# A change to a kernel

A Trainium2 kernel in raw Bass. Each change is traced through the code before it is run; then its result is given, and at the end why.

## The inputs

From the reference program:

~~~python
D_MODEL = 1024
BATCH = 1
SEQ = 128
DEPTH = 2
DEC_BATCH = 1
DEC_SEQ = 256
PAST_LEN = 128
GRID_W = 64
N_MIXERS = 2
N_DIFF = (DEPTH + 1) // 2
N_MLA = DEPTH // 2
N_MOD = 9
D_FF = 2816
DIFF_HEADS = 8
DIFF_HD = 64
DIFF_VD = 2 * DIFF_HD
MLA_HEADS = 16
MLA_NOPE = 64
MLA_ROPE = 32
MLA_QK = MLA_NOPE + MLA_ROPE
MLA_VD = 64
Q_RANK = 768
KV_RANK = 256
ROPE_THETA = 10000.0
EPS = 1e-6
Q_BLOCK = 128
DIFF_SCALE = DIFF_HD ** -0.5
MLA_SCALE = MLA_QK ** -0.5
kernel_name = "diffmla_macaron_adaln_prefix_step"
~~~

The reference program's inputs, by name, type and shape:

~~~text
x_prompt: float32 [1, 128, 1024]
x_sample: float32 [1, 256, 1024]
c: float32 [1, 1024]
cache_diff_k: float32 [1, 1, 128, 8, 2, 64]
cache_diff_v: float32 [1, 1, 128, 8, 128]
cache_mla_ckv: float32 [1, 1, 128, 256]
cache_mla_kpe: float32 [1, 1, 128, 32]
c_ctx: float32 [1024]
w_mod: float32 [2, 1024, 9216]
b_mod: float32 [2, 9216]
norm_g: float32 [2, 3, 1024]
ffn_w_in: float32 [2, 2, 1024, 5632]
ffn_w_out: float32 [2, 2, 2816, 1024]
diff_w_qkv: float32 [1, 1024, 3072]
diff_q_norm: float32 [1, 64]
diff_k_norm: float32 [1, 64]
diff_lambda: float32 [1, 4, 64]
diff_subln: float32 [1, 128]
diff_w_o: float32 [1, 1024, 1024]
mla_w_down: float32 [1, 1024, 1056]
mla_q_a_norm: float32 [1, 768]
mla_kv_a_norm: float32 [1, 256]
mla_w_q_up: float32 [1, 768, 1536]
mla_w_kv_up: float32 [1, 256, 2048]
mla_q_norm: float32 [1, 96]
mla_k_norm: float32 [1, 96]
mla_w_o: float32 [1, 1024, 1024]
~~~

## The kernel

This version passes the check below. Parts that the changes do not touch are left out, as marked.

~~~python
import math
from contextlib import ExitStack
import concourse.bass as bass
from concourse import mybir
import numpy as np
F32 = mybir.dt.float32
F32R = mybir.dt.float32r
ALU = mybir.AluOpType
ACT = mybir.ActivationFunctionType
AX = mybir.AxisListType
D = 1024
FF = 2816
P = 128
KD = D // P
KF = FF // P
T = 384
LAT = slice(0, 256)
CTX = slice(256, 384)
SEGS = ((0, CTX), (1, LAT))
NB = T // P
EPS = 1e-6
DEPTH = 2
DIFF_HEADS, DIFF_HD, DIFF_VD = 8, 64, 128
MLA_HEADS, NOPE, ROPE, MLA_VD = 16, 64, 32, 64
QK = NOPE + ROPE
Q_RANK, KV_RANK = 768, 256
DIFF_SCALE = DIFF_HD ** -0.5
MLA_SCALE = QK ** -0.5
LAM_INIT = 0.8 - 0.6 * math.exp(-0.3 * 0)
ROW = 512
_ORDER = [("in", 0, KF, 16 * P), ("out", 0, 2 * KD, 11 * P), ("qkv", 0, 12, 4 * ROW), ("wo", 0, 4, 16 * P),
# ... lines 32 to 34 left out
PHASE = {}
# ... lines 36 to 39 left out
PANELS = _n
START = 2
H_START = 4
MODS = DEPTH * 9 * KD
FIRST_MODS = 2 * KD
MOD_PLAN = {("in", 0): 4, ("out", 0): 2, ("in", 1): 2, ("out", 1): 4, ("in", 2): 2, ("out", 2): 4}
MODS_OF = {}
# ... lines 47 to 51 left out
def build_step(nc, d, o):
    ctx = ExitStack()
    with ctx:
        def sem(name):
            return ctx.enter_context(nc.semaphore(name))
        def sb(name, shape, dt=F32, where=ctx):
            return where.enter_context(nc.sbuf_tensor(name, shape, dt))
        x = sb("x", [P, KD, T])
        h_hi = sb("h_hi", [P, KD, T], F32R)
        h_lo = sb("h_lo", [P, KD, T], F32R)
# ... lines 62 to 64 left out
        hf = sb("hf", [P, 4, T])
# ... lines 66 to 73 left out
        modc = sb("modc", [P, DEPTH * 72, 2])
# ... lines 75 to 104 left out
        cond = sb("cond", [P, 2, D], where=early)
        ffn = ExitStack()
        wm = sb("wm", [P, 4, D], where=ffn)
        mod_prod = sb("mod_prod", [P, D], where=ffn)
        with ExitStack() as part:
            wm_first = sb("wm_first", [P, FIRST_MODS, D], where=part)
# ... lines 111 to 157 left out
            with ExitStack() as part2:
                mkT = sb("mkT", [P, MLA_HEADS, 4 * P], where=part2)
                msq4 = mkT[:, 12:16, :]
                with ExitStack() as part3:
                    mkn = sb("mkn", [P, 2, 4, 8, QK], where=part3)
                with ExitStack() as part3:
                    me = sb("me", [P, 3, ROW], where=part3)
                    ma = sb("ma", [P, 2, ROW], where=part3)
                    maT = sb("maT", [P, 2, ROW], where=part3)
        ps = ctx.enter_context(nc.psum_tensor("ps", [P, 8, ROW], F32))
        small_in = sem("small_in")
        cond_in = sem("cond_in")
        x_in = sem("x_in")
        params_in = sem("params_in")
        diff_in = sem("diff_in")
        mla_in = sem("mla_in")
        out_done = sem("out_done")
        y_done = sem("y_done")
        w_loaded = [sem(f"w_loaded{i}") for i in range(2)]
        w_hi_done = sem("w_hi_done")
        w_lo_done = sem("w_lo_done")
        panel_used = sem("panel_used")
        wmf_loaded = [sem(f"wmf_loaded{i}") for i in range(FIRST_MODS)]
        wm_loaded = {(ph, q): sem(f"wm_loaded_{ph[0]}{ph[1]}_{q}")
                     for ph, (_, mods) in MODS_OF.items() for q in range(mods)}
        pool_consts = sem("pool_consts")
        dve_consts = sem("dve_consts")
        cond_ready = sem("cond_ready")
        out_ready = sem("out_ready")
        mod_step = sem("mod_step")
        res_step = sem("res_step")
        ss_ready = sem("ss_ready")
        var_ready = sem("var_ready")
        rstd_ready = sem("rstd_ready")
        diag_ready = sem("diag_ready")
        bc_ready = sem("bc_ready")
        h_tmp = sem("h_tmp")
        h_aff = sem("h_aff")
        h_hi_done = sem("h_hi_done")
        h_lo_done = sem("h_lo_done")
# ... lines 198 to 268 left out
        def src_of(name, i):
            arr = d[{"in": "w_in", "out": "w_out", "qkv": "w_qkv", "wo": "w_o", "down": "w_down",
                     "qup": "w_qup", "kvup": "w_kvup"}[name]]
            return arr[i] if name in ("in", "out", "wo") else arr
        norms = [("in", 0), ("qkv", 0), ("in", 1), ("in", 2), ("down", 0), ("in", 3)]
        ffns = [("in", i) for i in range(4)]
        residuals = [("out", 0), ("wo", 0), ("out", 1), ("out", 2), ("wo", 1), ("out", 3)]
        RES_BASE = {ph: KD * (n + 1) for n, ph in enumerate(residuals)}
        C_BANK = (0, 1, 2, 6, 7, 3, 6, 7)
        def mdst(t):
            if t < 12:
                return mqT[:, 4 * (t // 3):4 * (t // 3) + 4, (t % 3) * P:(t % 3 + 1) * P]
            g, slot = divmod(t - 12, 4)
            return mkT[0:QK, 4 * g:4 * g + 4, slot * P:(slot + 1) * P]
        def ddst(t):
            if t < 6:
                return dqT[:, 4 * (t // 3):4 * (t // 3) + 4, (t % 3) * P:(t % 3 + 1) * P]
            g, slot = divmod(t - 6, 4)
            return dkT[:, 4 * g:4 * g + 4, slot * P:(slot + 1) * P]
        PIECES = (((0, 0, (0, 1, 2)), (2, 3 * P, (3,))), ((1, 0, (0, 1, 2)),))
        def pieces(u):
            return PIECES[u % 2]
        def exps_upto(u, per):
            return per * (3 * (u // 2) + (2 if u % 2 == 0 else 3))
        def h_val(n, k):
            return H_START + KD * n + k + 1
        block = ctx.enter_context(nc.Block())
        @block.sync
        def _(sp):
            def load(name, i, slot, at, n, guarded=True):
                base, count, width = PHASE[name, i]
                if guarded:
                    sp.wait_ge(w_hi_done, n - 1)
                    sp.wait_ge(w_lo_done, n - 1)
                sp.dma_start(w_raw[:, slot, 0:width], src_of(name, i)[at]).then_inc(w_loaded[slot], 16)
            def load_mods(ph, it):
                first_mod, mods = MODS_OF.get(ph, (0, 0))
                if mods:
                    sp.wait_ge(mod_step, it * (2 * mods) + 2 * first_mod)
                for q in range(mods):
                    sp.dma_start(wm[:, q, :], d["w_mod"][it * mods + (first_mod + q)]
                                 ).then_inc(wm_loaded[ph, q], 16)
            sp.dma_start(cond[:], d["cond"]).then_inc(cond_in, 16)
            sp.dma_start(x[:], d["xT"]).then_inc(x_in, 16)
            for k in range(KD):
                for q in (KD + k, k):
                    sp.dma_start(wm_first[:, q, :], d["w_mod"][q]).then_inc(wmf_loaded[q], 16)
                if k in (1, 5):
                    load("in", 0, k // 4, k // 4, k // 4, guarded=False)
            for name, i, count, width in _ORDER:
                base = PHASE[name, i][0]
                per = 4 if name == "out" else 2
                if (name, i) == ("in", 1):
                    sp.wait_ge(out_done, 16)
                for s in range(per):
                    if base > 0:
# ... lines 325 to 333 left out
            for k in range(0, KD, 2):
                sp.wait_ge(res_step, 4 * (START + RES_BASE["out", 3] + k + 2))
                sp.dma_start(o["yT"][k:k + 2].rearrange("k p t -> p k t"), x[:, k:k + 2, :]).then_inc(y_done, 16)
            sp.wait_ge(y_done, 16 * (KD // 2))
        @block.gpsimd
        def _(pool):
            nc.gpsimd.memset(ident[:], 0.0).then_inc(pool_consts, 1)
            nc.gpsimd.memset(ones[:], 1.0).then_inc(pool_consts, 1)
            pool.wait_ge(pool_consts, 2)
            nc.gpsimd.affine_select(out=ident[:], in_=ident[:], compare_op=ALU.not_equal, fill=1.0, base=0,
                                    pattern=[[-1, P]], channel_multiplier=1).then_inc(pool_consts, 1)
            def low(n, slot, width):
                pool.wait_ge(w_hi_done, n + 1)
                nc.gpsimd.tensor_tensor(w_lo[:, slot, 0:width], w_raw[:, slot, 0:width],
                                        w_hi[:, slot, 0:width].bitcast(F32), ALU.subtract).then_inc(w_lo_done, 1)
            def norm(n):
                pool.wait_ge(var_ready, n + 1)
                nc.gpsimd.tensor_tensor(rstd[:], var[:], nhalf[:, 0:NB], ALU.pow).then_inc(rstd_ready, 1)
                base, count, width = PHASE[norms[n]]
                low(base + (n > 0), int(n > 0), width)
                with pool.Fori(0, 2) as i:
                    for b in range(4):
                        pool.wait_ge(h_hi_done, i * 4 + (KD * n + b + 1))
                        nc.gpsimd.tensor_tensor(h_lo[:, i * 4 + b, :], hf[:, b, :],
                                                h_hi[:, i * 4 + b, :].bitcast(F32),
                                                ALU.subtract).then_inc(h_lo_done, 1)
                if n == 0:
                    low(1, 1, width)
            def lows(name, i):
                base, count, width = PHASE[name, i]
                with pool.Fori(1, count // 2) as it:
                    for s in range(2):
                        low(base + it * 2 + s, s, width)
            def second_low(name, i):
                base, count, width = PHASE[name, i]
                low(base + 1, 1, width)
            def next_low(name, i):
                base, count, width = PHASE[name, i]
                low(base, 0, width)
# ... lines 373 to 382 left out
            for h in range(DIFF_HEADS + 1):
                if h < DIFF_HEADS:
                    pool.wait_ge(ovar_ready, h + 1)
                    nc.gpsimd.tensor_tensor(orin[:, h % 2, :], ovar[:, h % 2, :], nhalf[:, 0:NB],
                                            ALU.pow).then_inc(orin_ready, 1)
                    pool.wait_ge(orin_ready, h + 1)
                    if h >= 2:
                        pool.wait_ge(oT_ready, h - 1)
                    nc.gpsimd.tensor_tensor(onrm[:, h % 2], oraw[:, h % 2],
                                            orin[:, h % 2, :].unsqueeze(2).to_broadcast([P, NB, DIFF_VD]),
                                            ALU.mult).then_inc(on_done, 1)
                if h >= 1:
                    pool.wait_ge(oT_hi, h)
                    nc.gpsimd.tensor_tensor(h_lo[:, h - 1, :], otf[:, (h - 1) % 2, :],
                                            h_hi[:, h - 1, :].bitcast(F32), ALU.subtract).then_inc(oT_lo, 1)
            lows("wo", 0)
            next_low("in", 1)
# ... lines 400 to 413 left out
            next_low("qup", 0)
            pool.wait_ge(dvar_ready, 1)
            nc.gpsimd.tensor_tensor(drin[:].rearrange("p a b -> p (a b)"), dvar[:].rearrange("p a b -> p (a b)"),
                                    nhalf[:, 0:2 * NB], ALU.pow).then_inc(drin_ready, 1)
            second_low("qup", 0)
            for j in range(KD):
                pool.wait_ge(cT_hi, j + 1)
                src = hf[:, j % 4, :] if j < 6 else ckvf[:, j - 6, :]
                nc.gpsimd.tensor_tensor(h_lo[:, j, :], src, h_hi[:, j, :].bitcast(F32),
                                        ALU.subtract).then_inc(cT_lo, 1)
            lows("qup", 0)
            next_low("kvup", 0)
# ... lines 426 to 436 left out
        def _(act):
            def high(n, slot, width):
                act.wait_ge(w_loaded[slot], (n - slot) * 8 + 16)
                act.wait_ge(panel_used, n + 1)
                nc.scalar.activation(w_hi[:, slot, 0:width], w_raw[:, slot, 0:width], ACT.Copy).then_inc(w_hi_done, 1)
            def high_of(name, i, k):
                base, count, width = PHASE[name, i]
                high(base + k, k % 2, width)
            def h_high(n):
                if n > 0:
                    high_of(*norms[n], 1)
                with act.Fori(0, 2) as i:
                    for b in range(4):
                        act.wait_ge(h_aff, i * 8 + (2 * KD * n + 2 * b + 2))
                        nc.scalar.activation(h_hi[:, i * 4 + b, :], hf[:, b, :], ACT.Copy).then_inc(h_hi_done, 1)
            def ffn_in(f):
                base, count, width = PHASE["in", f]
                def silu(i, b):
                    act.wait_ge(panel_used, i * 2 + (START + base + b + 1))
                    nc.scalar.activation(sg[:, b, :], ps[:, 2 * b, 0:T], ACT.Silu).then_inc(silu_done, 1)
                with act.Fori(0, KF // 2 - 1) as i:
                    for b in range(2):
                        silu(i, b)
                        high(i * 2 + (base + b + 2), b, width)
                silu(KF // 2 - 1, 0)
                high_of("out", f, 0)
                silu(KF // 2 - 1, 1)
            def ffn_out(f, after):
                base, count, width = PHASE["out", f]
                def four(i, last):
                    for s in range(4):
                        if s == 3 and last:
                            if after:
                                high_of(*after, 0)
                        else:
                            high(i * 4 + (base + s + 1), (s + 1) % 2, width)
                with act.Fori(0, KD // 2 - 1) as i:
                    four(i, False)
                four(KD // 2 - 1, True)
            def wo(l, after):
                high_of("wo", l, 2)
                high_of("wo", l, 3)
                high_of(*after, 0)
            def diff():
                U = 2 * DIFF_HEADS
                def exps(u):
                    act.wait_ge(nm_ready, u + 1)
                    for j, (qb, at, slots) in enumerate(pieces(u)):
                        cols = slice(at, at + len(slots) * P)
                        for c in range(2):
                            n = 2 * j + c
                            nc.scalar.activation(e[:, u % 3, c, cols], ps[:, 2 * (u % 3) + c, cols], ACT.Exp,
                                                 bias=nm[:, u % 3, n:n + 1], scale=DIFF_SCALE,
                                                 accum_out=rs[:, u % 3, n:n + 1]).then_inc(exp_done, 1)
                act.wait_ge(dve_consts, 1)
                high_of("qkv", 0, 2)
                for c in range(6):
# ... lines 494 to 497 left out
                    else:
# ... lines 499 to 503 left out
                        exps(0)
                    act.wait_ge(panel_used, START + base + 2 * c + 2)
                    if c < 4:
                        if c > 0:
                            act.wait_ge(red_done, c)
                        nc.scalar.activation(sq3[:], ps[:, b0:b0 + 3, :], ACT.Square).then_inc(sq_done, 1)
                        act.wait_ge(red_done, c + 1)
                        nc.scalar.activation(rms[:, 0:24], ssq[:, 0:24], ACT.Sqrt, bias=epsc[:, 0:1],
                                             scale=1.0 / DIFF_HD).then_inc(rms_done, 1)
                    else:
                        nc.scalar.activation(v_all[:, 1:4, (c - 4) * ROW:(c - 3) * ROW], ps[:, b0:b0 + 3, :],
                                             ACT.Copy).then_inc(v_done, 1)
                    if 2 * c + 4 < 12:
                        high_of("qkv", 0, 2 * c + 4)
# ... lines 518 to 522 left out
                def evac_aT(u):
                    n = ROW if u % 2 == 0 else T
                    act.wait_ge(t_ready, u + 1)
                    if u >= 2:
                        act.wait_ge(pv_ready, u - 1)
                    nc.scalar.activation(aT[:, u % 2, 0:n], ps[:, 6, 0:n], ACT.Copy).then_inc(at_done, 1)
                def out_squares(u):
                    act.wait_ge(o_done, u + 1)
                    for qb, at, slots in pieces(u):
                        nc.scalar.activation(osq[:, qb, :], oraw[:, (u // 2) % 2, qb, :], ACT.Square,
                                             accum_out=oss[:, (u // 2) % 2, qb:qb + 1]).then_inc(osq_done, 1)
                def out_head(h):
                    act.wait_ge(oT_f, h + 1)
                    nc.scalar.activation(h_hi[:, h, :], otf[:, h % 2, :], ACT.Copy).then_inc(oT_hi, 1)
# ... lines 537 to 547 left out
            def mla():
# ... lines 549 to 568 left out
                for c in range(4):
# ... lines 570 to 572 left out
                    else:
                        high_of("kvup", 0, 2 * c + 3 - 8)
                    act.wait_ge(panel_used, START + PHASE["qup", 0][0] + 2 * c + 2)
                    act.wait_ge(mred_done, c) if c else act.wait_ge(dvar_ready, 1)
                    nc.scalar.activation(msq3[:, :, 0:T], ps[:, b0:b0 + 3, 0:T], ACT.Square).then_inc(msq_done, 1)
                    act.wait_ge(mred_done, c + 1)
                    nc.scalar.activation(rms[:, 0:12], ssq[:, 0:12], ACT.Sqrt, bias=epsc[:, 0:1],
# ... lines 580 to 584 left out
                def evac(t):
                    act.wait_ge(mtr_ready, t + 1)
                    nc.scalar.activation(mdst(t), ps[0:QK, 6 + t % 2, :].rearrange("p (h t) -> p h t", h=4),
                                         ACT.Copy).then_inc(mtr_act, 1)
                def values(half):
                    act.wait_ge(kv_values, half + 1)
                    for at, bank in ((0, 6), (2, 0)):
                        nc.scalar.activation(mv_all[:, at:at + 2, half * ROW:(half + 1) * ROW],
                                             ps[:, bank:bank + 2, :], ACT.Copy).then_inc(mv_done, 1)
                def key_squares(half):
                    act.wait_ge(kv_keys, half + 1)
                    if half:
                        act.wait_ge(mred_done, 5)
                    nc.scalar.activation(msq4, ps[:, 2:6, :], ACT.Square).then_inc(msq_done, 1)
                def key_roots(half):
                    act.wait_ge(mred_done, 5 + half)
                    nc.scalar.activation(rms[:, 0:32], ssq[:, 0:32], ACT.Sqrt, bias=epsc[:, 0:1],
                                         scale=1.0 / QK).then_inc(mrms_done, 1)
# ... lines 603 to 614 left out
                U = 2 * MLA_HEADS
                def exps(u):
                    act.wait_ge(mnm_ready, u + 1)
                    for j, (qb, at, slots) in enumerate(pieces(u)):
                        cols = slice(at, at + len(slots) * P)
                        nc.scalar.activation(me[:, u % 3, cols], ps[:, u % 4, cols], ACT.Exp,
                                             bias=nm[:, u % 3, j:j + 1], scale=MLA_SCALE,
                                             accum_out=rs[:, u % 3, j:j + 1]).then_inc(mexp_done, 1)
                def evac_aT(u):
                    n = ROW if u % 2 == 0 else T
                    act.wait_ge(mt_ready, u + 1)
                    if u >= 2:
                        act.wait_ge(mpv_ready, u - 1)
                    nc.scalar.activation(maT[:, u % 2, 0:n], ps[:, 4 + u % 2, 0:n], ACT.Copy).then_inc(mat_done, 1)
                exps(0)
                exps(1)
# ... lines 631 to 634 left out
                    if u + 2 < U:
                        exps(u + 2)
            for dst, name in ((bmod, "b_mod"), (norm_g, "norm_g")):
                act.dma_start(dst[:], d[name]).then_inc(small_in, 16)
            for dst, name in ((ropes, "ropes"), (gq, "gq"), (gm, "gm"), (subg, "subg"), (gdown, "gdown"),
                              (lamp, "lamp"), (kpw, "kpw")):
                act.dma_start(dst[:], d[name]).then_inc(params_in, 16)
            act.wait_ge(cond_in, 16)
            nc.scalar.activation(cond[:], cond[:], ACT.Silu).then_inc(cond_ready, 1)
            high_of("in", 0, 0)
            h_high(0)
            high_of("in", 0, 1)
            ffn_in(0)
            ffn_out(0, ("qkv", 0))
            act.wait_ge(panel_used, START + PHASE["qkv", 0][0])
            act.wait_ge(mod_step, 2 * MODS_OF["in", 1][0])
            act.dma_start(kn[:, 0, :], d["cache_k"]).then_inc(diff_in, 16)
            act.dma_start(v_all[:, 0, :], d["cache_v"]).then_inc(diff_in, 16)
            h_high(1)
            diff()
# ... lines 655 to 660 left out
            ffn_out(2, ("down", 0))
            act.wait_ge(panel_used, START + PHASE["down", 0][0])
            act.dma_start(cck[:], d["cache_ckv"]).then_inc(mla_in, 16)
            act.dma_start(kpe[:, 0, :], d["cache_kpe"]).then_inc(mla_in, 16)
# ... lines 665 to 671 left out
        def _(v):
# ... lines 673 to 675 left out
            v.sem_inc(prod_ready, START)
            v.sem_inc(h_lo_done, H_START)
            v.sem_inc(proj_free, START)
            v.sem_inc(res_step, 4 * START)
            def squares(i_dc, k, last_inc=1):
                v.wait_ge(res_step, i_dc * 4 + (4 * START + 2))
                nc.vector.tensor_tensor(square, x[:, k, :], x[:, k, :], ALU.mult).then_inc(res_step, 1)
                v.wait_ge(res_step, i_dc * 4 + (4 * START + 3))
                nc.vector.tensor_tensor(sqacc[:], sqacc[:], square, ALU.add).then_inc(res_step, 1)
            def mod_chunk(q, panel, loaded, before=None):
                before = q if before is None else before
                v.wait_ge(*loaded)
                for s in range(2):
                    if not (isinstance(before, int) and before == 0):
                        v.wait_ge(mod_step, before * 2 + (s - 1))
                    nc.vector.scalar_tensor_tensor(mod_prod[:] if s == 0 else panel, panel, 1.0, cond[:, s, :],
                                                   ALU.mult, ALU.mult,
                                                   accum_out=modc[:, bass.ds(q, 1), s]).then_inc(mod_step, 1)
            def mod_ring(ph, i, part, parts):
                first_mod, mods = MODS_OF.get(ph, (0, 0))
                for q in range(part * mods // parts, (part + 1) * mods // parts):
                    mod_chunk(i * mods + (first_mod + q), wm[:, q, :], (wm_loaded[ph, q], i * 16 + 16))
            def norm(n, layer, part):
                shift, scale = 72 * layer + 24 * part, 72 * layer + 24 * part + 8
                def invert():
                    v.wait_ge(ss_ready, n + 1)
                    nc.vector.tensor_scalar(var[:], ps[:, 7, 0:NB], 1.0 / D, EPS, ALU.mult,
                                            ALU.add).then_inc(var_ready, 1)
                    v.wait_ge(rstd_ready, n + 1)
                    for b in range(NB):
                        nc.vector.tensor_scalar(diag[:, b, :], ident[:], rstd[:, b:b + 1], None,
                                                ALU.mult).then_inc(diag_ready, 1)
                def one_plus_scale(ks):
                    nc.vector.scalar_tensor_tensor(gmul[:, ks], modc[:, scale + ks.start:scale + ks.stop, :], 1.0,
                                                   norm_g[:, 3 * layer + part, ks], ALU.add,
                                                   ALU.mult).then_inc(gains, 1)
                def chunk(i, b):
                    v.wait_ge(h_lo_done, i * 4 + (KD * n + b + 1))
                    nc.vector.tensor_tensor(hf[:, b, :], x[:, i * 4 + b, :], ps[:, 6, 0:T],
                                            ALU.mult).then_inc(h_tmp, 1)
                    v.wait_ge(h_tmp, i * 4 + (KD * n + b + 1))
                    for s, seg in SEGS:
                        nc.vector.tensor_scalar(hf[:, b, seg], hf[:, b, seg], gmul[:, bass.ds(i * 4 + b, 1), s],
                                                modc[:, bass.ds(i * 4 + (shift + b), 1), s], ALU.mult,
                                                ALU.add).then_inc(h_aff, 1)
                if n == 0:
                    invert()
                    v.wait_ge(cond_ready, 1)
                    v.wait_ge(small_in, 32)
                    for k in range(KD):
                        for s, q in enumerate((KD + k, k)):
                            mod_chunk(q, wm_first[:, q, :], (wmf_loaded[q], 16), before=2 * k + s)
                        v.wait_ge(mod_step, 4 * k + 4)
                        for q in (KD + k, k):
                            nc.vector.tensor_tensor(modc[:, q, :], modc[:, q, :], bmod[:, q, :],
                                                    ALU.add).then_inc(gains, 1)
                        v.wait_ge(gains, 3 * k + 2)
                        one_plus_scale(slice(k, k + 1))
                        v.wait_ge(gains, 3 * k + 3)
                        if k == 0:
                            v.wait_ge(bc_ready, 1)
                        chunk(k // 4, k % 4)
                    return
                v.wait_ge(mod_step, 2 * (scale + 8))
                nc.vector.tensor_tensor(modc[:, shift:scale + 8, :], modc[:, shift:scale + 8, :],
                                        bmod[:, shift:scale + 8, :], ALU.add).then_inc(gains, 1)
                v.wait_ge(gains, gain_count["norm", n] - 1)
                one_plus_scale(slice(0, KD))
                invert()
                v.wait_ge(gains, gain_count["norm", n])
                v.wait_ge(bc_ready, n + 1)
                with v.Fori(0, 2) as i:
                    for b in range(4):
                        chunk(i, b)
# ... lines 750 to 753 left out
            def residual(n, layer, part, factor):
# ... lines 755 to 757 left out
                final = n == 5
                v.wait_ge(mod_step, 2 * (gate + 8))
                nc.vector.tensor_tensor(modc[:, gate:gate + 8, :], modc[:, gate:gate + 8, :],
                                        bmod[:, gate:gate + 8, :], ALU.add).then_inc(gains, 1)
                v.wait_ge(gains, gain_count["res", n] - 2)
                nc.vector.tensor_scalar(gres[:], modc[:, gate:gate + 8, :], factor, None,
# ... lines 764 to 767 left out
                def chunk(k, b, dc):
                    for s, seg in SEGS:
                        nc.vector.scalar_tensor_tensor(x[:, bass.ds(k, 1), seg].rearrange("p a t -> p (a t)"),
                                                       ps[:, 4 + b, seg], gres[:, bass.ds(k, 1), s],
                                                       x[:, bass.ds(k, 1), seg].rearrange("p a t -> p (a t)"),
                                                       ALU.mult, ALU.add).then_inc(res_step, 3 if final and s else 1)
                    if not final:
                        squares(dc, k)
                if name == "out":
                    with v.Fori(0, KD // 2) as i:
                        for b in range(2):
                            mod_ring((name, f), i, b, 2)
                            v.wait_ge(panel_used, i * 4 + (START + base + 2 * b + 2))
                            chunk(i * 2 + b, b, i * 2 + (rb + b))
                else:
                    with v.Fori(0, 2) as i:
                        for pn in range(2):
                            for b in range(2):
                                if pn == 1 and b == 0:
                                    v.wait_ge(out_ready, i + (2 * f + 1))
                                else:
                                    v.wait_ge(panel_used, i * 2 + (START + base + pn + 1))
                                chunk(i * 4 + 2 * pn + b, b - 2 * pn, i * 4 + (rb + 2 * pn + b))
            def ffn_in(f):
                base = PHASE["in", f][0]
                with v.Fori(0, KF // 2) as i:
                    for b in range(2):
                        m = KF * f + b + 1
                        mod_ring(("in", f), i, b, 2)
                        v.wait_ge(panel_used, i * 2 + (START + base + b + 1))
                        v.wait_ge(silu_done, i * 2 + m)
                        nc.vector.tensor_tensor(prod[:, b, :], ps[:, 2 * b + 1, 0:T], sg[:, b, :],
                                                ALU.mult).then_inc(prod_ready, 1)
                        v.wait_ge(prod_ready, i * 2 + (START + m))
                        nc.vector.tensor_copy(g_hi[:, i * 2 + b, :], prod[:, b, :]).then_inc(g_hi_done, 1)
                        v.wait_ge(g_hi_done, i * 2 + m)
                        nc.vector.tensor_tensor(g_lo[:, i * 2 + b, :], prod[:, b, :],
                                                g_hi[:, i * 2 + b, :].bitcast(F32), ALU.subtract).then_inc(g_ready, 1)
            count = [0]
            def step(ins):
                count[0] += 1
                ins.then_inc(dve, 1)
                v.wait_ge(dve, count[0])
# ... lines 811 to 824 left out
            def diff():
# ... lines 826 to 857 left out
                U = 2 * DIFF_HEADS
                def top(u):
                    v.wait_ge(s_ready, u + 1)
                    for j, (qb, at, slots) in enumerate(pieces(u)):
                        ins = nc.vector.tensor_reduce(mx[:, u % 3, 2 * j:2 * j + 2],
                                                      ps[:, 2 * (u % 3):2 * (u % 3) + 2, at:at + len(slots) * P],
                                                      AX.X, ALU.max)
                    n = 2 * len(pieces(u))
                    step(ins)
                    nc.vector.tensor_scalar(nm[:, u % 3, 0:n], mx[:, u % 3, 0:n], -DIFF_SCALE, None,
                                            ALU.mult).then_inc(nm_ready, 1)
# ... lines 869 to 888 left out
                def out_copy(u):
                    h = u // 2
                    v.wait_ge(pv_ready, u + 1)
                    if h >= 2:
                        v.wait_ge(on_done, h - 1)
                    dst, n = (oraw[:, h % 2, 0::2, :], 2) if u % 2 == 0 else (oraw[:, h % 2, 1:2, :], 1)
                    nc.vector.tensor_copy(dst, ps[:, 7, 0:n * P].rearrange("p (b t) -> p b t", b=n)
                                          ).then_inc(o_done, 1)
# ... lines 897 to 919 left out
            def square_latent(n):
                lo, hi = ((0, ROW), (ROW, Q_RANK), (Q_RANK, D))[n]
                if n < 2:
                    v.wait_ge(cn_done, n + 1)
                for b in range(NB):
                    src = cn[:, b, lo:hi]
                    ins = nc.vector.scalar_tensor_tensor(msq3[:, b, lo % ROW:lo % ROW + hi - lo], src, 1.0, src,
                                                         ALU.mult, ALU.mult, accum_out=dss[:, b, n:n + 1])
                step(ins)
            def mla():
# ... lines 930 to 990 left out
                for half in range(2):
# ... lines 992 to 995 left out
                    nc.vector.tensor_tensor(s4, s4, kpss[:].unsqueeze(2).to_broadcast([P, 4, 8]),
                                            ALU.add).then_inc(mred_done, 1)
                    v.wait_ge(mrms_done, 5 + half)
                    step(nc.vector.reciprocal(rinv[:, 0:32], rms[:, 0:32]))
# ... lines 1000 to 1018 left out
                U = 2 * MLA_HEADS
                def top(u):
                    v.wait_ge(ms_ready, u + 1)
                    for j, (qb, at, slots) in enumerate(pieces(u)):
                        ins = nc.vector.tensor_reduce(mx[:, u % 3, j:j + 1], ps[:, u % 4, at:at + len(slots) * P],
                                                      AX.X, ALU.max)
                    n = len(pieces(u))
                    step(ins)
                    nc.vector.tensor_scalar(nm[:, u % 3, 0:n], mx[:, u % 3, 0:n], -MLA_SCALE, None,
                                            ALU.mult).then_inc(mnm_ready, 1)
# ... lines 1029 to 1034 left out
                def scale(u):
                    n = len(pieces(u))
                    v.wait_ge(mexp_done, exps_upto(u, 1))
                    step(nc.vector.reciprocal(ri[:, u % 3, 0:n], rs[:, u % 3, 0:n]))
                    if u >= 2:
                        v.wait_ge(mt_ready, u - 1)
                    for j, (qb, at, slots) in enumerate(pieces(u)):
                        cols = slice(at, at + len(slots) * P)
                        ins = nc.vector.tensor_scalar(ma[:, u % 2, cols], me[:, u % 3, cols],
                                                      ri[:, u % 3, j:j + 1], None, ALU.mult)
                    ins.then_inc(ma_done, 1)
                for u in range(U + 2):
# ... lines 1047 to 1049 left out
                        top(u + 2)
                    if u >= 5 and u % 4 == 1:
                        pr = u // 4 - 1
                        bank = 6 + pr % 2
                        v.wait_ge(mpv_ready, 4 * pr + 4)
                        nc.vector.tensor_copy(h_hi[:, pr, :], ps[:, bank, 0:T]).then_inc(mo_hi, 1)
                        v.wait_ge(mo_hi, pr + 1)
                        nc.vector.tensor_tensor(h_lo[:, pr, :], ps[:, bank, 0:T],
                                                h_hi[:, pr, :].bitcast(F32), ALU.subtract).then_inc(mo_lo, 1)
            v.wait_ge(x_in, 16)
            squares_all = wm[:].rearrange("p a b -> p (a b)")[:, 0:KD * T].rearrange("p (k t) -> p k t", k=KD)
            nc.vector.tensor_tensor(squares_all, x[:], x[:], ALU.mult).then_inc(res_step, 4 * KD - 1)
            v.wait_ge(res_step, 4 * START + 4 * KD - 1)
            nc.vector.tensor_reduce(sqacc[:], squares_all.rearrange("p k t -> p t k"), AX.X,
                                    ALU.add).then_inc(res_step, 1)
            norm(0, 0, 0)
            v.wait_ge(params_in, 112)
            nc.vector.tensor_tensor(lamt[:], lamp[:, 0::2, :], lamp[:, 1::2, :], ALU.mult).then_inc(lam_step, 1)
            v.wait_ge(lam_step, 1)
            nc.vector.tensor_reduce(lams[:], lamt[:], AX.X, ALU.add).then_inc(lam_step, 1)
            nc.vector.tensor_copy(kpw_hi[:], kpw[:]).then_inc(kpw_done, 1)
            v.wait_ge(kpw_done, 1)
            nc.vector.tensor_tensor(kpw_lo[:], kpw[:], kpw_hi[:].bitcast(F32), ALU.subtract).then_inc(kpw_done, 1)
            ffn_in(0)
            residual(0, 0, 0, 0.5)
# ... lines 1075 to 1090 left out
        def _(pe):
            def mm3(out, l_hi, l_lo, r_hi, r_lo, first, last):
                nc.tensor.matmul(out, l_hi, r_hi, start=first, stop=False)
                nc.tensor.matmul(out, l_hi, r_lo, start=False, stop=False)
                return nc.tensor.matmul(out, l_lo, r_hi, start=False, stop=last)
            def norm(n):
                pe.wait_ge(res_step, 4 * (START + KD * (n + 1)))
                for b in range(NB):
                    mm = nc.tensor.matmul(ps[:, 7, b:b + 1], sqacc[:, b * P:(b + 1) * P], ones[:, 0:1],
                                          start=True, stop=True)
                mm.then_inc(ss_ready, 1)
                for b in range(NB):
                    pe.wait_ge(diag_ready, NB * n + b + 1)
                    mm = nc.tensor.matmul(ps[:, 6, b * P:(b + 1) * P], ones[:], diag[:, b, :], start=True,
                                          stop=True)
                mm.then_inc(bc_ready, 1)
            def w_tile(slot, t, n=P):
                return w_hi[:, slot, t * n:(t + 1) * n], w_lo[:, slot, t * n:(t + 1) * n]
            def ffn_in(f, n):
                base = PHASE["in", f][0]
                with pe.Fori(0, KF // 2) as i:
                    for b in range(2):
                        pe.wait_ge(w_lo_done, i * 2 + (base + b + 1))
                        pe.wait_ge(prod_ready, i * 2 + (KF * f + b + 1))
                        for k in range(KD):
                            if b == 0:
                                pe.wait_ge(h_lo_done, h_val(n, k))
                            for half in range(2):
                                mm = mm3(ps[:, 2 * b + half, 0:T], *w_tile(b, KD * half + k), h_hi[:, k, :],
                                         h_lo[:, k, :], k == 0, k == KD - 1)
                        mm.then_inc(panel_used, 1)
            def ffn_out(f):
                base = PHASE["out", f][0]
                rb = RES_BASE["out", f]
                kh = KF // 2
                with pe.Fori(0, KD // 2) as i:
                    for b in range(2):
                        pe.wait_ge(res_step, i * 8 + (4 * (rb + b) + 2))
                        for half in range(2):
                            pe.wait_ge(w_lo_done, i * 4 + (base + 2 * b + half + 1))
                            for k in range(kh):
                                if b == 0 and (k == 0 or half and k == kh - 1):
                                    pe.wait_ge(g_ready, KF * f + (kh if not half else KF - 1 if k == 0 else KF))
                                mm = mm3(ps[:, 4 + b, 0:T], *w_tile(half, k), g_hi[:, kh * half + k, :],
                                         g_lo[:, kh * half + k, :], half == 0 and k == 0, half == 1 and k == kh - 1)
                            mm.then_inc(panel_used, 1)
# ... lines 1137 to 1159 left out
            def project(s, kh, per, width, hk, banks, first, last, waits=None):
                for kk in range(per):
                    if waits is not None:
                        pe.wait_ge(waits[0], waits[1] + kh * per + kk)
                    for blk in range(NB):
                        k = hk + kh * per + kk
                        mm = mm3(ps[:, banks + blk, 0:width], h_hi[:, k, blk * P:(blk + 1) * P],
                                 h_lo[:, k, blk * P:(blk + 1) * P], *w_tile(s, kk, width),
                                 first and kk == 0, last and kk == per - 1)
                return mm
            def diff():
                base = PHASE["qkv", 0][0]
                def half(i, c, kh):
                    pe.wait_ge(w_lo_done, i * 4 + (base + 2 * c + kh + 1))
                    project(kh, kh, 4, ROW, 0, 3 * c, kh == 0, kh == 1,
                            (h_lo_done, h_val(1, 0)) if c == 0 else None).then_inc(panel_used, 1)
                def free(i, c):
                    pe.wait_ge(proj_free, i * 2 + (c + 1))
# ... lines 1178 to 1199 left out
                U = 2 * DIFF_HEADS
                def scores(u):
                    h = u // 2
                    if u >= 3:
                        pe.wait_ge(exp_done, exps_upto(u - 3, 2))
                    for qb, at, slots in pieces(u):
                        n = len(slots) * P
                        for c in range(2):
                            r = slice(DIFF_HD * c, DIFF_HD * (c + 1))
                            mm = nc.tensor.matmul(ps[:, 2 * (u % 3) + c, at:at + n], dqT[r, h, qb * P:(qb + 1) * P],
                                                  dkT[r, h, slots[0] * P:slots[0] * P + n], start=True, stop=True)
                    mm.then_inc(s_ready, 1)
                def turn(u):
                    pe.wait_ge(a_done, u + 1)
                    if u >= 1:
                        pe.wait_ge(at_done, u)
                    for kb in range(4 if u % 2 == 0 else 3):
                        mm = nc.tensor.transpose(ps[:, 6, kb * P:(kb + 1) * P], a[:, u % 2, kb * P:(kb + 1) * P],
                                                 ident[:])
                    mm.then_inc(t_ready, 1)
                def values(u):
                    h = u // 2
                    pe.wait_ge(at_done, u + 1)
                    if u >= 1:
                        pe.wait_ge(o_done, u)
                    for j, (qb, at, slots) in enumerate(pieces(u)):
                        for kb, slot in enumerate(slots):
                            mm = nc.tensor.matmul(ps[:, 7, j * P:(j + 1) * P],
                                                  aT[:, u % 2, at + kb * P:at + (kb + 1) * P],
                                                  v_all[:, slot, h * DIFF_VD:(h + 1) * DIFF_VD], start=kb == 0,
                                                  stop=kb == len(slots) - 1)
                    mm.then_inc(pv_ready, 1)
                def out_turn(h):
                    pe.wait_ge(on_done, h + 1)
                    for b in range(NB):
                        mm = nc.tensor.transpose(ps[:, 6, b * P:(b + 1) * P], onrm[:, h % 2, b, :], ident[:])
                    mm.then_inc(oT_ready, 1)
# ... lines 1237 to 1257 left out
                def last_turns(k):
                    for at, h in ((0, DIFF_HEADS - 2), (5, DIFF_HEADS - 1)):
                        if k == at:
                            pe.wait_ge(at_done, U)
                            pe.wait_ge(oT_f, h)
                            out_turn(h)
                return last_turns
            def mla():
# ... lines 1266 to 1310 left out
                def up(half, part, banks):
                    for slot in range(4):
                        for kk in range(2):
                            l_hi = cck_hi[:, kk, :] if slot == 0 else h_hi[:, 6 + kk, (slot - 1) * P:slot * P]
                            l_lo = cck_lo[:, kk, :] if slot == 0 else h_lo[:, 6 + kk, (slot - 1) * P:slot * P]
                            mm = mm3(ps[:, banks[slot], :], l_hi, l_lo, *w_tile(half, 2 * part + kk, ROW), kk == 0,
                                     kk == 1)
                    return mm
                def evacuated(t):
                    if t < 20:
                        return mtr_act, t + 1
                    return (mtr_dve, (t - 20) // 2 + 1) if t % 2 else (mtr_act, 20 + (t - 20) // 2 + 1)
# ... lines 1323 to 1338 left out
                V_BANKS, K_BANKS = (6, 7, 0, 1), (2, 3, 4, 5)
# ... lines 1340 to 1360 left out
                U = 2 * MLA_HEADS
                def scores(u):
                    h = u // 2
                    if u >= 4:
                        pe.wait_ge(mexp_done, exps_upto(u - 4, 1))
                    for qb, at, slots in pieces(u):
                        n = len(slots) * P
                        mm = nc.tensor.matmul(ps[:, u % 4, at:at + n], mqT[:, h, qb * P:(qb + 1) * P],
                                              mkT[0:QK, h, slots[0] * P:slots[0] * P + n], start=True, stop=True)
                    mm.then_inc(ms_ready, 1)
                def turn(u):
                    pe.wait_ge(ma_done, u + 1)
                    if u >= 2:
                        pe.wait_ge(mat_done, u - 1)
                    for kb in range(4 if u % 2 == 0 else 3):
                        mm = nc.tensor.transpose(ps[:, 4 + u % 2, kb * P:(kb + 1) * P],
                                                 ma[:, u % 2, kb * P:(kb + 1) * P], ident[:])
                    mm.then_inc(mt_ready, 1)
# ... lines 1379 to 1441 left out
def kernel(x_prompt, x_sample, c, cache_diff_k, cache_diff_v, cache_mla_ckv, cache_mla_kpe, c_ctx,
# ... lines 1443 to 1447 left out
    A = np.asarray
    def every(a, *shape):
        return np.broadcast_to(A(a).reshape((1,) + shape), (P,) + shape)
# ... lines 1451 to 1483 left out
    d = {k: nc.dram_tensor("in_" + k, a.shape, F32, kind="ExternalInput").ap() for k, a in arrays.items()}
    o = {k: nc.dram_tensor("out_" + k, s, F32, kind="ExternalOutput").ap() for k, s in outs.items()}
# ... lines 1486 to 1493 left out
~~~

## The check

Each version is built for the chip and then run in the instruction-level simulator with its race detector on. The run must end, and the outputs must be finite and agree with the reference within bounds. A version can fail by a data race, a semaphore race, a deadlock, NaN or inf, wrong values, a read of memory that it has not written, or a refusal by the build. The simulator fills memory that was never written with NaN and refuses most reads of bytes that still belong to an earlier tile. The race detector takes semaphore waits and drains, with what follows from them, as order. Queue order serves between TensorE's matmuls and transposes, except in the row-tile case below; on another engine it does not order a compute instruction's write after an earlier compute instruction's read, whatever the distance. It also counts as data races, when nothing orders them, two engines on one PSUM bank and 32-partition quadrant, reads included; two matmuls from different row tiles of one tiling mode into one bank and quadrant; and two Pool instructions in which different Q7 cores both read or both write the same 16 partitions, the cores being counted from each operand's start partition. A wait on an engine's compute instruction covers its earlier compute instructions. Most reads of SBUF or PSUM bytes last written under another tensor's name are refused, padding included.

## Change 1, to the kernel above

~~~diff
--- before.py
+++ after.py
@@ -164,6 +164,7 @@
                     me = sb("me", [P, 3, ROW], where=part3)
                     ma = sb("ma", [P, 2, ROW], where=part3)
                     maT = sb("maT", [P, 2, ROW], where=part3)
+        squares_all = wm[:].rearrange("p a b -> p (a b)")[:, 0:KD * T].rearrange("p (k t) -> p k t", k=KD)
         ps = ctx.enter_context(nc.psum_tensor("ps", [P, 8, ROW], F32))
         small_in = sem("small_in")
         cond_in = sem("cond_in")
@@ -184,6 +185,9 @@
         dve_consts = sem("dve_consts")
         cond_ready = sem("cond_ready")
         out_ready = sem("out_ready")
+        first_prod = sem("first_prod")
+        first_sum = sem("first_sum")
+        x_squared = sem("x_squared")
         mod_step = sem("mod_step")
         res_step = sem("res_step")
         ss_ready = sem("ss_ready")
@@ -346,19 +350,38 @@
                 pool.wait_ge(w_hi_done, n + 1)
                 nc.gpsimd.tensor_tensor(w_lo[:, slot, 0:width], w_raw[:, slot, 0:width],
                                         w_hi[:, slot, 0:width].bitcast(F32), ALU.subtract).then_inc(w_lo_done, 1)
+            def first_product(k):
+                pool.wait_ge(wmf_loaded[k], 16)
+                if k == 0:
+                    pool.wait_ge(cond_ready, 1)
+                if k >= 2:
+                    pool.wait_ge(first_sum, k - 1)
+                nc.gpsimd.tensor_tensor(wm[:, 2 + k % 2, :], wm_first[:, k, :], cond[:, 1, :],
+                                        ALU.mult).then_inc(first_prod, 1)
             def norm(n):
                 pool.wait_ge(var_ready, n + 1)
                 nc.gpsimd.tensor_tensor(rstd[:], var[:], nhalf[:, 0:NB], ALU.pow).then_inc(rstd_ready, 1)
                 base, count, width = PHASE[norms[n]]
-                low(base + (n > 0), int(n > 0), width)
+                if n == 0:
+                    for k in range(KD + 1):
+                        if k < KD:
+                            first_product(k)
+                        if k == 1:
+                            low(0, 0, width)
+                        if k > 0:
+                            pool.wait_ge(h_hi_done, k)
+                            nc.gpsimd.tensor_tensor(h_lo[:, k - 1, :], hf[:, (k - 1) % 4, :],
+                                                    h_hi[:, k - 1, :].bitcast(F32),
+                                                    ALU.subtract).then_inc(h_lo_done, 1)
+                    low(1, 1, width)
+                    return
+                low(base + 1, 1, width)
                 with pool.Fori(0, 2) as i:
                     for b in range(4):
                         pool.wait_ge(h_hi_done, i * 4 + (KD * n + b + 1))
                         nc.gpsimd.tensor_tensor(h_lo[:, i * 4 + b, :], hf[:, b, :],
                                                 h_hi[:, i * 4 + b, :].bitcast(F32),
                                                 ALU.subtract).then_inc(h_lo_done, 1)
-                if n == 0:
-                    low(1, 1, width)
             def lows(name, i):
                 base, count, width = PHASE[name, i]
                 with pool.Fori(1, count // 2) as it:
@@ -443,8 +466,7 @@
                 base, count, width = PHASE[name, i]
                 high(base + k, k % 2, width)
             def h_high(n):
-                if n > 0:
-                    high_of(*norms[n], 1)
+                high_of(*norms[n], 1)
                 with act.Fori(0, 2) as i:
                     for b in range(4):
                         act.wait_ge(h_aff, i * 8 + (2 * KD * n + 2 * b + 2))
@@ -641,8 +663,18 @@
                 act.dma_start(dst[:], d[name]).then_inc(params_in, 16)
             act.wait_ge(cond_in, 16)
             nc.scalar.activation(cond[:], cond[:], ACT.Silu).then_inc(cond_ready, 1)
-            high_of("in", 0, 0)
-            h_high(0)
+            act.wait_ge(x_in, 16)
+            nc.scalar.activation(squares_all, x[:], ACT.Square).then_inc(x_squared, 1)
+            for k in range(KD + 1):
+                if k < KD:
+                    act.wait_ge(first_prod, k + 1)
+                    nc.scalar.activation(wm[:, 2 + k % 2, :], wm[:, 2 + k % 2, :], ACT.Copy,
+                                         accum_out=modc[:, k, 1:2]).then_inc(first_sum, 1)
+                if k == 0:
+                    high_of("in", 0, 0)
+                else:
+                    act.wait_ge(h_aff, 2 * k)
+                    nc.scalar.activation(h_hi[:, k - 1, :], hf[:, (k - 1) % 4, :], ACT.Copy).then_inc(h_hi_done, 1)
             high_of("in", 0, 1)
             ffn_in(0)
             ffn_out(0, ("qkv", 0))
@@ -682,15 +714,15 @@
                 nc.vector.tensor_tensor(square, x[:, k, :], x[:, k, :], ALU.mult).then_inc(res_step, 1)
                 v.wait_ge(res_step, i_dc * 4 + (4 * START + 3))
                 nc.vector.tensor_tensor(sqacc[:], sqacc[:], square, ALU.add).then_inc(res_step, 1)
-            def mod_chunk(q, panel, loaded, before=None):
+            def mod_chunk(q, panel, loaded, before=None, conds=2):
                 before = q if before is None else before
                 v.wait_ge(*loaded)
-                for s in range(2):
+                for s in range(conds):
                     if not (isinstance(before, int) and before == 0):
                         v.wait_ge(mod_step, before * 2 + (s - 1))
                     nc.vector.scalar_tensor_tensor(mod_prod[:] if s == 0 else panel, panel, 1.0, cond[:, s, :],
                                                    ALU.mult, ALU.mult,
-                                                   accum_out=modc[:, bass.ds(q, 1), s]).then_inc(mod_step, 1)
+                                                   accum_out=modc[:, bass.ds(q, 1), s]).then_inc(mod_step, 3 - conds)
             def mod_ring(ph, i, part, parts):
                 first_mod, mods = MODS_OF.get(ph, (0, 0))
                 for q in range(part * mods // parts, (part + 1) * mods // parts):
@@ -724,8 +756,9 @@
                     v.wait_ge(small_in, 32)
                     for k in range(KD):
                         for s, q in enumerate((KD + k, k)):
-                            mod_chunk(q, wm_first[:, q, :], (wmf_loaded[q], 16), before=2 * k + s)
+                            mod_chunk(q, wm_first[:, q, :], (wmf_loaded[q], 16), before=2 * k + s, conds=2 - s)
                         v.wait_ge(mod_step, 4 * k + 4)
+                        v.wait_ge(first_sum, k + 1)
                         for q in (KD + k, k):
                             nc.vector.tensor_tensor(modc[:, q, :], modc[:, q, :], bmod[:, q, :],
                                                     ALU.add).then_inc(gains, 1)
@@ -1056,12 +1089,9 @@
                         v.wait_ge(mo_hi, pr + 1)
                         nc.vector.tensor_tensor(h_lo[:, pr, :], ps[:, bank, 0:T],
                                                 h_hi[:, pr, :].bitcast(F32), ALU.subtract).then_inc(mo_lo, 1)
-            v.wait_ge(x_in, 16)
-            squares_all = wm[:].rearrange("p a b -> p (a b)")[:, 0:KD * T].rearrange("p (k t) -> p k t", k=KD)
-            nc.vector.tensor_tensor(squares_all, x[:], x[:], ALU.mult).then_inc(res_step, 4 * KD - 1)
-            v.wait_ge(res_step, 4 * START + 4 * KD - 1)
+            v.wait_ge(x_squared, 1)
             nc.vector.tensor_reduce(sqacc[:], squares_all.rearrange("p k t -> p t k"), AX.X,
-                                    ALU.add).then_inc(res_step, 1)
+                                    ALU.add).then_inc(res_step, 4 * KD)
             norm(0, 0, 0)
             v.wait_ge(params_in, 112)
             nc.vector.tensor_tensor(lamt[:], lamp[:, 0::2, :], lamp[:, 1::2, :], ALU.mult).then_inc(lam_step, 1)
~~~

### Trace

1. The hunks in order.
   - `squares_all`, the view of `wm` elements 0 to 3071, moves to the allocation section.
   - Semaphores `first_prod`, `first_sum` and `x_squared` are added.
   - Pool gains `first_product(k)`, writing `wm[:, 2 + k % 2, :]`. Its `norm(0)` becomes an unrolled loop over k = 0..8, with `low(0,0,width)` at k = 1 and `low(1,1,width)` after the loop.
   - `h_high` always calls `high_of(*norms[n], 1)`.
   - ACT squares `x` into `squares_all`, then per k runs an in-place Copy of `wm[:, 2 + k % 2, :]` with `accum_out=modc[:, k, 1:2]`, interleaved with the `h_hi` casts.
   - `mod_chunk` gains `conds` and increments `mod_step` by `3 - conds`.
   - DVE `norm(0)` runs one condition for q = k and waits `first_sum`.
   - The DVE square is removed; the reduce increments `res_step` by `4 * KD`.

2. `res_step`. DVE starts it at 4*2 = 8. The old pair added 31 + 1; the reduce now adds 32, giving 40. PE `norm(0)` waits `4 * (START + KD * 1)` = 40. The removed self-wait at 39 covered the square's result; `v.wait_ge(x_squared, 1)` now does that, and ACT's own `act.wait_ge(x_in, 16)` precedes the square, so DVE's later reads of `x` inherit the load. The count agrees.

3. `squares_all` against the new products. KD*T = 3072 = 3*1024, so the squares fill `wm[:, 0:3]`. Can Pool overwrite `wm[:,2]` at k = 0 before the reduce reads it? Pool `norm(0)` begins with `pool.wait_ge(var_ready, 1)`. DVE raises that after `ss_ready`, which PE raises after `res_step` 40, the reduce's completion. The chain closes it.

4. Product slots. k = 0 uses slot 2, k = 1 slot 3, k = 2 slot 2 after `first_sum` >= 1, k = 7 slot 3 after `first_sum` >= 6, which is the sum of k = 5. ACT reads after `first_prod` >= k+1. Pool and ACT are mutually ordered on both slots. Pool's inputs are covered by `wmf_loaded[k]` and, once at k = 0, `cond_ready`.

5. Operands. Pool's multiply uses SBUF fp32 only, on all partitions, so the PSUM ban does not arise. ACT Copy with an accumulator output is the form that the Trainium skill's ScalarE activation-table page describes: the accumulator adds the fp32 results along the free dimension. The output `modc[:, k, 1:2]` is one value per partition. DVE writes `modc[:, k, 0]` meanwhile, which are other bytes.

6. `mod_step`. At k = 0, q = 8 adds 1 and 1 (value 2), then q = 0 with `conds=1` adds 2 (value 4). Its s = 0 wait is `before * 2 - 1` = 1, covering the earlier write of `mod_prod`. At k = 3 the values go 12, 13, 14, 16; the q = 3 wait is 13. At k = 7: 28, 29, 30, 32. The next chunk's s = 0 wait, 4k+3, is met only by the jump to 4k+4, after the `mod_prod` writer. All increments come from DVE. The total of 32 equals 2*FIRST_MODS. The q = k panel is no longer overwritten, so DVE and Pool both only read it.

7. `modc` reads. `v.wait_ge(mod_step, 4 * k + 4)` and `v.wait_ge(first_sum, k + 1)` both precede the bias add of `modc[:, k, :]`, so both condition columns are complete. The column for q = KD+k still comes from DVE alone.

8. Could the three engines block each other?
   - k = 0: Pool gives `first_prod` 1; ACT sums, then makes panel 0's high part, with `panel_used` needing 1.
   - k = 1: Pool gives `first_prod` 2, then `low(0)` needs `w_hi_done` 1, already on its way. ACT sums k = 1, then waits `h_aff` 2, which DVE reaches after `first_sum` 1. Pool then waits `h_hi_done` 1.
   - k = 4: DVE's chunk needs `h_lo_done` 5, that is H_START 4 plus `h_lo[0]`, which Pool issued in its trip k = 1.
   - k = 8: ACT casts `h_hi[7]` after `h_aff` 16; Pool makes `h_lo[7]`, then `low(1)` after ACT's `high_of("in", 0, 1)`.

   Each wait points backwards, and SP's initial loads carry no wait. No cycle appears here.

9. `hf` reuse. DVE chunk k waits `h_lo_done` >= k+1, hence `h_lo[k-4]` is done; Pool had waited `h_hi_done` for that index, so ACT's read is done too. Later tensors over `wm_first` bytes that DVE writes follow `first_sum` 8, which covers Pool's reads.

10. Who else writes `wm` slots 2 and 3? SP does: `load_mods` issues `sp.dma_start(wm[:, q, :], ...)` for q = 0..3 in phase ("in", 0), where MOD_PLAN gives 4. Its printed guard is `sp.wait_ge(mod_step, it * (2 * mods) + 2 * first_mod)`. With the first 16 modulations consumed up front, `first_mod` = 16 and at it = 0 the guard is 32. Does `mod_step` 32 imply that ACT and Pool have finished with the slots?

11. Slot 2 first. Its last user is k = 6. DVE waits `first_sum` >= 7 in its k = 6 trip, before it issues either k = 7 chunk. So 32 is reached only after ACT's Copy of k = 6. Slot 2 is ordered.

12. Slot 3. Its last user is k = 7. DVE reaches 32 at `mod_chunk(7, ..., conds=1)`; only then does it execute `v.wait_ge(first_sum, 8)`. At 32 DVE has seen only `first_sum` 7. The other wait it took, `h_lo_done` >= 7 in chunk 6, means `h_lo[2]`, Pool's trip k = 3, and says nothing of product 7. So the q = 3 DMA into `wm[:, 3, :]` is not ordered by this guard after `first_product(7)` or ACT's Copy number 8, which reads and rewrites the same 4 KiB per partition.

13. Can another SP wait close it? Before the phase loop SP has only unguarded loads, and `if base > 0` skips panels 0 and 1 for base 0. The calls of `load_mods` lie in left-out lines. A guarded load of panel 3 placed before the first call would wait `w_lo_done` 2, which follows Pool's loop. A load of panel 2 waits only for 1, which follows `low(0)`, too early. The diff adds no SP wait, and the printed function relies on `mod_step` alone. That count used to cover every `wm` user, because squares and modulations were all DVE work; it no longer does.

14. Consequence. The DMA can land between Pool's product and ACT's sum, or ACT's in-place write can spoil the new panel. Even where timing spares the values, the accesses have no order between them, so a detector based on waits objects.

15. Weighing. Counts, operands, slot rotation and progress hold. The fault is the unordered pair on `wm[:, 3, :]`: the first `load_mods` DMA, freed by `mod_step` 32, against Pool's product and ACT's Copy for k = 7. The only doubt is the position of the left-out call. The forecast is a data race.

Verdict before the run: it fails with a data race (chance of passing: 17 in 100).

### Result

The version failed with a data race.

~~~text
RaceCondition: Single-core race (core 0)
WRITE(wm) without proper synchronization with prior op WRITE(wm) which is Activation instruction #26, but this WRITE is only synchronized with Activation instructions through #24. The current op is SDMA packets on HWDGE queue of SP (qSPDynamicHW) engines 0,1,2,3,4,5,6,7,8,9,10,11,12,13,14,15 (#23 on engine 0).
Prior Instruction I-1567 : ACT Activation wait:S[first_prod]>=8 out=[dt.float32@wm_set+3072:[[4096, 128], [1, 1024]], dt.float32@modc_set+15:[[288, 128], [1, 1]]] in=[dt.float32@wm_set+3072:[[4096, 128], [1, 1024]], 0, 1, 0] func=ActivationFunctionType.Copy  update:S[first_sum]++1
Current Instruction I-76 :  SP DMACopy out=[dt.float32@wm_set+3072:[[4096, 128], [1, 1024]]] in=[dt.float32@in_w_mod_set+2490368:[[1024, 128], [1, 1024]]] queue=qSPDynamicHW mode=Copy oob_is_err=True cce_op=AluOpType.bypass single_packet=False ant_dge_precooked=True  update:S[wm_loaded_in0_3]+=16
~~~

## Trying a fix

Step 12 found it: Activation #26, the Copy at `first_prod` 8, is unordered before SP's DMA into `wm_set+3072`, slot 3; order reaches only #24, the k = 6 Copy. A repair needs `first_sum` 8 before `load_mods` writes; waiting on SP leaves DVE's overlap intact.

~~~diff
--- before.py
+++ after.py
@@ -310,4 +310,5 @@
                 if mods:
                     sp.wait_ge(mod_step, it * (2 * mods) + 2 * first_mod)
+                    sp.wait_ge(first_sum, KD)
                 for q in range(mods):
                     sp.dma_start(wm[:, q, :], d["w_mod"][it * mods + (first_mod + q)]
~~~

With `first_sum` 8 SP follows ACT's last Copy, and through `first_prod` 8 also Pool's last product. The `mod_step` guard still covers DVE's use of the slots. The wait needs no load behind it: all `wm_first` panels and panel 0 are issued earlier, so no cycle appears. Later trips find 8 already reached. What remains is a second fault that the early stop hid, perhaps in left-out code over `wm_first`. Chance of passing: 88 in 100.

The patched version passed the check.

The run confirms that SP's wait on `first_sum` 8 supplies the missing order and that no second fault hides behind it in the simulator; the patched version was not run on a chip. The patch cures the fault and keeps the whole change. It gives up a little overlap: the DMAs into slots 0 to 2 now also wait for the last Copy, and the wait is repeated, already met, on later trips. By the printed lines, a wait for `first_sum` 8 on DVE before its last `mod_chunk` would also make `mod_step` 32 carry the order, but DVE would then wait earlier; this was not run.

## Why change 1 failed

The deciding rule is the checker's: only waits and drains, and what follows from them, order one engine after another, so a count raised by DVE carries another engine's work only as far as DVE had waited for it. The Trainium skill's architecture page agrees: engines run in parallel and unsynchronized access is a real hazard. In the passing kernel DVE alone had used `wm` until then, and its own count covered those uses.

On a chip the panel or the sum could be spoilt, depending on timing; not run.

The trace in hindsight. Steps 11 and 12 decided it, and both hold: slot 2 was ordered and slot 3 was open. Recounted, `res_step` 40, `mod_step` 28, 29, 30, 32 at k = 7, and Pool's k = 7 wait of 6 hold too.

Step 13 left open where the `load_mods` calls stand, in left-out lines; the message settles that no earlier SP wait covers the pair. Step 10's 16 rested on left-out lines of `MODS_OF`; the source offset 2490368 is panel 19, which is 16 + 3, and confirms it. Step 8's `panel_used` start value is also not printed. The patched version, which adds only a wait, supports the progress and counts of steps 2 to 9 in the simulator.

To carry over. When work on a shared buffer moves from one engine to others, check every later writer of that buffer: a guard on the old engine's count covers the new users only up to what that engine had waited for when it raised the count.
